# A change to a kernel

A Trainium2 kernel in raw Bass. Each change is traced through the code before it is run; then its result is given, and at the end why.

## The inputs

From the reference program:

~~~python
D_MODEL = 1024
BATCH = 1
SEQ = 256
DEPTH = 2
HEAD_DIM = 64
ROPE_THETA = 10000.0
RMS_EPS = 1e-6
QBLK = 128
NEG_INF = -1e30
GRID_W = 64
NA_HEADS = 8
NA_ROWS = 8
NA_COLS = 16
NA_WIDTH = NA_HEADS * HEAD_DIM
MLA_HEADS = 8
MLA_Q_RANK = 256
MLA_KV_RANK = 128
MLA_NOPE = 64
MLA_ROPE = 32
MLA_V = 64
DIL_PAIRS = ((128, 1), (512, 4), (2048, 16))
DIL_GROUPS = len(DIL_PAIRS)
DIL_HEADS = D_MODEL // HEAD_DIM
D_FF = 4 * D_MODEL
N_EVEN = (DEPTH + 1) // 2
N_ODD = DEPTH // 2
EVEN_IN = 3 * NA_WIDTH + MLA_Q_RANK + MLA_KV_RANK + MLA_ROPE
EVEN_MIX = NA_WIDTH + MLA_HEADS * MLA_V
ODD_IN = DIL_GROUPS * 3 * DIL_HEADS * HEAD_DIM
ODD_MIX = DIL_HEADS * HEAD_DIM
DEPTH_2 = 1
LRU_WIDTH = 512
LRU_HEADS = 8
LRU_HEAD_DIM = LRU_WIDTH // LRU_HEADS
LRU_CONV = 4
LRU_C = 8.0
MOBA_HEADS = 8
MOBA_HEAD_DIM = 64
MOBA_WIDTH = MOBA_HEADS * MOBA_HEAD_DIM
MOBA_BLOCK = 256
MOBA_TOPK = 3
MOBA_Q_CHUNK = 16
MEM_LEN = 256
XATTN_HEADS = 4
XATTN_HEAD_DIM = 128
N_BRANCH = 3
FFN_CONV = 3
def setup_inputs(seed=0):
    out = dict(first_inputs(seed))
    for name, value in second_inputs(seed + 1).items():
        if name != "x":
            out[name + "_2"] = value
    return out
def setup_inputs(seed=0):
    import zlib
    import numpy as np
    out = dict(_drawn_inputs(seed))
    spreads = {}
    factors = {'ev_q_norm': 4.441,
     'ev_kv_norm': 2.824,
     'mix_norm_gain_2': 3.376,
     'lru_b_a_2': 30.812,
     'lru_b_x_2': 8.0,
     'mem_norm_gain_2': 8.0,
     'ffn_norm_gain_2': 4.158,
     'ffn_conv_b_2': 5.937,
     'final_norm_gain_2': 8.071,
     'lru_conv_b_2': 3.485}
    for name, (base, spread) in spreads.items():
        noise = np.random.default_rng([zlib.crc32(name.encode()), seed]).standard_normal(out[name].shape)
        drawn = base * np.exp(spread * noise) if base else spread * noise
        out[name] = __import__('jax').numpy.asarray(drawn.astype(out[name].dtype))
    for name, factor in factors.items():
        out[name] = (out[name] * factor).astype(out[name].dtype)
    return out
~~~

## The kernel

This version passes the check below. Parts that the changes do not touch are left out, as marked.

~~~python
import numpy as np
import concourse.bass as bass
from concourse import mybir
from contextlib import ExitStack
F32 = mybir.dt.float32
F32R = mybir.dt.float32r
ALU = mybir.AluOpType
ACT = mybir.ActivationFunctionType
AX = mybir.AxisListType
P = 128
S = 256
D = 1024
# ... lines 13 to 21 left out
    at, out = 0, {}
# ... lines 23 to 65 left out
class Tally:
# ... lines 67 to 70 left out
    def tell(self, sem, *events, by=1):
        n = self.count[sem.name] = self.count.get(sem.name, 0) + by
        for event in events:
            if self.rehearsing:
                assert event not in self.value, event
                self.value[event] = sem, n
            assert self.value[event] == (sem, n), event
        return sem, by
    def at(self, event):
        return self.value.get(event, (None, 0)) if self.rehearsing else self.value[event]
# ... lines 81 to 83 left out
class Once:
    def __init__(self, engine):
        self.engine, self.seen = engine, {}
    def wait_ge(self, sem, value):
        if sem is not None and self.seen.get(sem.name, 0) < value:
            self.seen[sem.name] = value
            self.engine.wait_ge(sem, value)
BLEND = ([("gate", j) for j in range(8)] + [("branch", 0), ("gate", 8), ("branch", 1), ("gate", 9), ("branch", 2), ("gate", 10),
                                            ("gate", 11), ("branch", 3), ("branch", 4), ("branch", 5)])
def weight_plan(A):
    plan = []
    def add(name, w, k0, kc, c0, cols, split=True):
# ... lines 96 to 109 left out
        for half in range(2):
# ... lines 111 to 153 left out
NA, MLA, DIL, MOBA, XA_ = "na", "mla", "dil", "moba", "xa"
# ... lines 155 to 192 left out
UQ, UKV = 8, 9
# ... lines 194 to 197 left out
def build(nc, A, out):
    with ExitStack() as ctx:
        def sb(name, shape, dtype=F32):
            return ctx.enter_context(nc.sbuf_tensor(name, shape, dtype))
        def sem(name):
            return ctx.enter_context(nc.semaphore(name))
        vat, nvec = columns(VECS)
        fat, nfvec = columns(FVECS)
        raw, wlo = [], []
        for i in range(RAW):
            with nc.sbuf_tensor(f"raw{i}", [P, 2048], F32) as t:
                raw.append(t)
            wlo.append(sb(f"wlo{i}", [P, 2048], F32R))
# ... lines 211 to 217 stand in the diff
        MK = sb("MK", [P, 4, S])
        MV = sb("MV", [P, 2, 512])
        SN = sb("SN", [P, 3, 512])
        PT = sb("PT", [P, 3, 512])
        TA = [sb(f"TA{i}", [P, 512]) for i in range(2)]
        TB = [sb(f"TB{i}", [P, 512]) for i in range(2)]
        SQ = sb("SQ", [P, 3, 512])
        rows_ = TA[0][:, 0:384].rearrange("p (k n) -> p k n", k=3)
        stat = sb("stat", [P, 3, 8])
        RS = sb("RS", [P, 2, 264])
        ones = sb("ones", [P, P])
        ident = sb("ident", [P, P])
        namask = sb("namask", [P, 64])
        V = sb("V", [P, nvec])
        FV = sb("FV", [P, nfvec])
        lru = sb("lru", [P, 40])
        GG = sb("GG", [P, 8])
        ps = [ctx.enter_context(nc.psum_tensor(f"ps{i}", [P, 512], F32)) for i in range(8)]
        s_product, s_score, s_turn, s_value = sem("s_product"), sem("s_score"), sem("s_turn"), sem("s_value")
        s_whi, s_xhi, s_act_out, s_exp, s_square, s_root, s_act = (sem(n) for n in (
            "s_whi", "s_xhi", "s_act_out", "s_exp", "s_square", "s_root", "s_act"))
        s_wlo, s_xlo, s_dve_out, s_max, s_soft, s_sum, s_dve = (sem(n) for n in (
# ... lines 240 to 249 stand in the diff
        assert len(plan) == SLABS
        bank_of, released = {}, {UQ: ["qpw"], UKV: [("product", "vm", 1)]}
        def f32(ap):
            return ap.bitcast(F32)
        def pair(ap):
            return ap.rearrange("p (m t) -> p m t", m=2)
        def twice(r):
            return r.unsqueeze(1).broadcast_to([P, 2, S])
        def big(at, n, *shape):
            v = BIG[:, at:at + n]
# ... lines 260 to 266 left out
        def gain(name, c):
            return V[:, vat[name] + c:vat[name] + c + 1]
        def fcol(name, c):
            return FV[:, fat[name] + c:fat[name] + c + 1]
        def raw_of(n):
            _, _, kc, cols, _ = plan[n]
            return raw[n % RAW][:, 0:kc * cols].rearrange("p (c n) -> p c n", c=kc)
        def whi_of(n):
            _, _, kc, cols, _ = plan[n]
            return whi[split_at(n) % PARTS][:, 0:kc * cols].rearrange("p (c n) -> p c n", c=kc)
        def wlo_of(n):
            _, _, kc, cols, _ = plan[n]
            return wlo[n % RAW][:, 0:kc * cols].rearrange("p (c n) -> p c n", c=kc)
        def split(n):
            return n < SLABS and plan[n][4]
        def pooled(n):
            name = plan[n][0]
            if name == "w1":
                return plan[n - 3][0] != "w1"
            if name == "branch":
                return sum(p[0] == "branch" for p in plan[:n]) > 1
            return name in ("out2", "in2", "fg")
        def ahead_of(n):
            return [1, 2] if n == 0 else [n + 2] if n + 2 < SLABS else []
        def acc(slot):
            return SQ[:, slot, :]
        xrow = big(0, 2048, 2)
# ... lines 294 to 304 stand in the diff
        knw = big(7680, 512, 8)
        qnw = big(9216, 1024).rearrange("p (c h d) -> p c h d", c=2, h=8)
        qrw = big(10240, 512).rearrange("p (c h d) -> p c h d", c=2, h=8)
        qpw = big(10752, 512).rearrange("p (c h d) -> p c h d", c=2, h=8)
        uqv = raw_of(UQ).rearrange("p c (h d) -> p c h d", h=8)
        ukvv = raw_of(UKV)[:, 0, :].rearrange("p (h d) -> p h d", h=8)
        MH, ML = part(HL, 0, 8), part(HL, 2048, 8)
        kw = [(OH if a == 0 else OL)[:, :, :].rearrange("p a n -> p (a n)").rearrange("p (c s r d) -> p c s r d", c=8, s=2, r=4)
              for a in range(2)]
        mrow = [MK[:, :, :].rearrange("p a n -> p (a n)"), MV[:, :, :].rearrange("p a n -> p (a n)")]
        QKV = [[big(4608 * par + 512 * n, 512) for n in range(9)] for par in range(3)]
# ... lines 316 to 319 left out
        QB, KB, VB = big(2048, 1024, 4), big(3072, 1024, 4), big(4096, 1024, 2)
        QX, GT = big(5120, 1024, 4), big(6144, 6144, 24)
        XC, AR, UI, UM = (big(12288 + 1024 * n, 1024, 4) for n in range(4))
# ... lines 323 to 327 left out
        MG = big(14336, 2048, 8)
# ... lines 329 to 331 left out
        WIDE = {"odd": ("product", "down", 0, 3, 1), "even2": ("product", "down", 1, 3, 1)}
        def x_ready(stage):
            return [(XH[:, c, :], XL[:, c, :], ("xhi", stage, c), ("xlo", stage, c)) for c in range(8)]
# ... lines 335 to 338 left out
        def o_ready(first):
            def last(c):
                return {EVEN: c, ODD: 8 + 2 * c + 1, LAST: 24 + c}[first]
            return [(OH[:, c, :], OL[:, c, :], ("ohi", last(c)), ("olo", last(c))) for c in range(8)]
        def y_ready():
# ... lines 344 to 349 stand in the diff
        def tensor(pe):
            once = Once(pe)
            used, turn_no = [None] * 8, [0]
            def bank(use):
                i = turn_no[0] % 8
                turn_no[0] += 1
                if used[i] is not None:
                    once.wait_ge(*at(("taken", *used[i])))
                used[i] = use
                bank_of[use] = i
                return ps[i]
            def product(to, l, r, event=None, first=True, last=True, late=False):
                n = len(l)
                terms = [(c, a, b) for c in range(n) for a, b in ((0, 0), (1, 0), (0, 1))]
                if late:
                    terms = [(c, a, b) for a, b in ((0, 0), (0, 1), (1, 0)) for c in range(n)]
                for k, (c, a, b) in enumerate(terms):
                    once.wait_ge(*at(l[c][2 + a]))
                    once.wait_ge(*at(r[c][2 + b]))
                    m = pe.matmul(to, l[c][a], r[c][b], start=first and k == 0, stop=last and k == 3 * n - 1)
                if event is not None:
                    m.then_inc(*tell(s_product, event))
            def features(n, x, late=False):
                b = bank(("slab", n))
# ... lines 374 to 379 stand in the diff
                    xt = [(h[:, t * P:t * P + P], l[:, t * P:t * P + P], mh, ml) for h, l, mh, ml in x]
                    product(b[:, t * S:t * S + S], xt, w_ready(n, len(x), 0, S), ("product", "slab", n) if t else None)
                released[n] = [("product", "slab", n)]
            def sums(name, slot, n=2, cols=False, dilated=False):
                a = acc(2 if dilated else slot)
                b = bank(("root", name))
# ... lines 386 to 389 left out
                if cols:
# ... lines 391 to 394 left out
                m.then_inc(*tell(s_product, ("product", "root", name)))
            def turn_in(use, src, loaded, c2):
                b = bank(use)
                once.wait_ge(*at("ident"))
                once.wait_ge(*at(loaded))
                for c in range(2):
                    for t in range(2):
                        cc = 2 * c2 + c
                        m = pe.transpose(b[:, c * S + t * P:c * S + t * P + P], src[t][:, cc * P:(cc + 1) * P], ident[:, :])
                m.then_inc(*tell(s_product, ("product", *use)))
            def score_parts(u):
# ... lines 406 to 416 left out
                if kind == DIL:
                    (hb, j, t), found = dilated_of(n), []
                    p0 = 64 * (j % 2)
                    for g, (a, k0, w) in enumerate([(0, 0, 256), (256, t * P, 128), (384, t * P, 128)]):
                        q, k = (pair(QKV[hb % 3][3 * g + i])[p0:p0 + 64, j // 2, :] for i in range(2))
# ... lines 422 to 473 left out
            def values(g):
                b = bank(("value", g))
# ... lines 476 to 478 left out
                for k in range(len(parts[members(g)[0]])):
                    for u in members(g):
                        v, (lo, hi), (a, z), start, stop = parts[u][k]
                        p0, n, _, _ = place_of(u)
                        m = pe.matmul(b[p0:p0 + n, a:z], v, PT[:, u % 3, lo:hi], start=start, stop=stop)
# ... lines 484 to 491 left out
            def project(n, x, k, half):
                for j in (2 * half, 2 * half + 1):
                    b = bank(("onto", n, j))
                    for m in range(2):
                        product(b[:, m * S:(m + 1) * S], w_ready(n, 2, (2 * j + m) * P, P), x[2 * k:2 * k + 2],
                                ("product", "onto", n, j) if m else None)
                released[n] = [("product", "onto", n, 3)]
            def down(name, n0, x):
                ns = len(x) // 8
                for j in range(4):
                    b = [bank(("down", name, j, m)) for m in range(2)]
                    for s in range(ns):
                        n = n0 + ns * j + s
                        for m in range(2):
                            event = ("product", "down", name, j, m) if s == ns - 1 else ("weights", n) if m else None
                            product(b[m][:, 0:S], w_ready(n, 8, m * P, P), x[8 * s:8 * s + 8], event, first=s == 0, last=s == ns - 1)
                        released[n] = [event]
            def mlp(layer, norm, slot):
                for j in range(16):
                    features(W1[layer] + j, x_ready(f"mlp{layer}"))
                    if j == 0:
                        sums(norm, slot)
                down(layer, W2[layer], h_ready(layer, 32))
            b = bank(("mixgain",))
            once.wait_ge(*at("mixrows"))
# ... lines 517 to 527 stand in the diff
                once.wait_ge(*at("vec"))
                pe.transpose(b[:, 0:n], rows_[0:n, k, :], ident[0:n, 0:n]).then_inc(*tell(s_product, ("product", "vec", k)))
            def latent_kv():
                b = bank(("slab", 4))
                product(b[:, 0:S], w_ready(4, 8, 0, P), x, ("product", "slab", 4))
                released[4] = [("product", "slab", 4), ("kw", 1)]
                sums("nq", 1)
            def rotary_key():
                b = bank(("kr",))
                for s in range(2):
                    w = [(*(kw[a][:, c, s].rearrange("p r d -> p (r d)") for a in range(2)), ("kw", 0), ("kw", 1)) for c in range(8)]
                    product(b[:, s * S:s * S + S], w, x, ("product", "kr") if s else None)
                sums("nk", 1, n=1)
            def latent_queries():
                for j in range(2):
                    b = bank(("qn", j))
# ... lines 544 to 550 left out
                    mm.then_inc(*tell(s_product, ("product", "qn", j)))
                for j in range(2):
                    b = bank(("qr", j))
# ... lines 554 to 558 left out
                    mm.then_inc(*tell(s_product, ("product", "qr", j)))
            def latent_keys():
                for j in range(2):
                    b = bank(("kn", j))
# ... lines 563 to 568 left out
                    mm.then_inc(*tell(s_product, ("product", "kn", j)))
                for t in range(2):
                    b = bank(("vm", t))
                    once.wait_ge(*at(("raw", UKV)))
                    pe.matmul(b[:, :], CK[:, 0, t * P:(t + 1) * P], ukvv[:, :, 64:128], start=True, stop=True).then_inc(
                        *tell(s_product, ("product", "vm", t)))
# ... lines 575 to 632 left out
            def lru_gate(n):
                for j in range(2):
# ... lines 635 to 642 left out
                    mm.then_inc(*tell(s_product, ("product", "lru", n, j)))
# ... lines 644 to 693 left out
            def rows_out(j):
                b = bank(("rows", j))
                once.wait_ge(*at(("gained", j)))
# ... lines 697 to 699 left out
                m.then_inc(*tell(s_product, ("product", "rows", j)))
# ... lines 701 to 716 left out
            m.then_inc(*tell(s_product, ("product", "last")))
            rows_out(3)
        def scalar(act):
            once = Once(act)
            temp = [None]
            def high(n):
                if not split(n):
                    return
                before = split_at(n) - PARTS
                if before >= 0:
                    for event in released.get(before if before < 8 else before + 2, ()):
                        once.wait_ge(*at(event))
                once.wait_ge(*at(("raw", n)))
                act.activation(whi_of(n), raw_of(n), ACT.Copy, scale=1.0).then_inc(*tell(s_whi, ("whi", n)))
            def ahead(n):
                for k in ahead_of(n):
                    high(k)
# ... lines 734 to 753 left out
            def gained(stage, c, g, *ready):
                for event in ready:
                    once.wait_ge(*at(event))
                act.activation(XH[:, c, :], XT[:, c, :], ACT.Copy, scale=g).then_inc(*tell(s_xhi, ("xhi", stage, c)))
            def gained_dilated(stage, c, g, *ready):
# ... lines 759 to 763 left out
                m.then_inc(*tell(s_xhi, ("xhi", stage, c)))
            def take(use, ready=()):
                once.wait_ge(*at(("product", *use)))
                for event in ready:
                    once.wait_ge(*at(event))
                return ps[bank_of.get(use, 0)]
# ... lines 770 to 774 left out
            def exponentials(u):
                biased = kind_of(u)[0] in (NA, DIL, MOBA)
                src = SN[:, u % 3, :] if biased else ps[bank_of.get(("score", u), 0)]
# ... lines 778 to 780 left out
                for k, (lo, hi) in enumerate(parts_of(u)):
                    m = act.activation(SN[:, u % 3, lo:hi], src[:, lo:hi], ACT.Exp, bias=stat[:, u % 3, k:k + 1],
                                       scale=-1.0 if biased else 1.0, accum_out=stat[:, u % 3, 2 + k:3 + k])
                m.then_inc(*tell(s_exp, ("exp", u), *(() if biased else [("taken", "score", u)])))
            def probs(u):
# ... lines 786 to 789 left out
                act.activation(PT[:, u % 3, 0:w], ps[bank_of.get(("turn", u), 0)][:, 0:w], ACT.Copy, scale=1.0).then_inc(
                    *tell(s_act_out, ("probs", u), ("taken", "turn", u)))
            def outputs(g):
                _, _, c, (t0, t1) = place_of(members(g)[0])
                h, v = OH[:, c, t0:t1], ps[bank_of.get(("value", g), 0)][:, 0:t1 - t0]
# ... lines 795 to 797 left out
                act.activation(h, v, ACT.Copy, scale=1.0).then_inc(*tell(s_xhi, ("ohi", g)))
# ... lines 799 to 805 left out
            def mlp(layer, norm, slot, follow):
                for j in range(16):
# ... lines 808 to 810 left out
                    b = take(("slab", W1[layer] + j), [("hlo", layer, j - 2)] if j > 1 else ())
# ... lines 812 to 814 left out
                    act.activation(HH[:, 512 * j:512 * j + 512], TB[j % 2][:, :], ACT.Copy, scale=1.0).then_inc(
                        *tell(s_xhi, ("hhi", layer, j)))
                    if layer == 1 and j == 0:
                        once.wait_ge(*at("lam min"))
                        act.activation(L[1], L[0], ACT.Exp).then_inc(*tell(s_act, "lam exp"))
                for j in range(4):
# ... lines 821 to 836 stand in the diff
            tokens_out(2, lambda t: VA[:, t, 0:256], r0c, ("root", "n0"))
            def memory_high(c2):
                v = pair(take(("mem", c2), [("taken", "vm", 1), "qr", ("taken", "vec", 1)])[:, :])
                for c in (2 * c2, 2 * c2 + 1):
                    act.activation(MH[:, c, :], v[:, c % 2, :], ACT.Copy, scale=gain("memg", c)).then_inc(*tell(s_xhi, ("mhi", c)))
            def memory_square(c2):
                square("mem", 1, c2, pair(ps[bank_of.get(("mem", c2), 0)][:, :]), ("mlo", 2 * c2 + 1), ("taken", "mem", c2),
                       after="ck")
            for s in range(19):
# ... lines 846 to 858 left out
                if s == 4:
                    ahead(8)
                    for j in range(2):
                        b = take(("qn", j))
                        act.activation(QN[:, 2 * j:2 * j + 2, :], pair(b[:, :]), ACT.Copy, scale=96.0 ** -0.5).then_inc(
                            *tell(s_act_out, ("taken", "qn", j)))
                if s == 5:
                    ahead(9)
                    for j in range(2):
                        b = take(("kn", j))
                        act.activation(KN[:, 2 * j:2 * j + 2, :], pair(b[:, :]), ACT.Copy, scale=1.0).then_inc(
                            *tell(s_act_out, ("taken", "kn", j)))
                    for t in range(2):
                        b = take(("vm", t))
                        act.activation(VM[:, t, :], b[:, :], ACT.Copy, scale=1.0).then_inc(*tell(s_act_out, ("taken", "vm", t)))
# ... lines 874 to 897 left out
            act.dma_start(dmask, A["c_dmask"]).then_inc(*tell(s_dmask, by=16))
            act.dma_start(ropef, A["c_ropef"]).then_inc(*tell(s_dmask, "dmask", by=16))
            swaps = [0]
            def odd_slab(hb, i):
                n, (g, w) = SLAB_ODD + 9 * hb + i, ORDER[i]
                ahead(n)
                dst = QKV[hb % 3][i]
# ... lines 905 to 914 left out
                act.activation(TA[k][:, :], b[:, :], ACT.Copy, scale=1.0).then_inc(*tell(s_act_out, ("copied", n)))
# ... lines 916 to 945 left out
            def lru_gate(n):
                dst, bl = ((AR, "ba"), (UI, "bx"))[n]
# ... lines 948 to 953 left out
            for n in range(12):
# ... lines 955 to 975 left out
                if n == 9:
                    once.wait_ge(*at("lru ratio"))
                    act.activation(UM, UM, ACT.Sqrt, scale=2.0).then_inc(*tell(s_act, "lru root"))
            def gate(j):
                ahead(BLENDS + BLEND.index(("gate", j)))
            def branch(i):
                n, half = i // 2, i % 2
                ahead(BLENDS + BLEND.index(("branch", i)))
                if n == 2:
                    for j in range(2):
                        q = 2 * half + j
                        once.wait_ge(*at(("merged", q)))
                        act.activation(GH[:, 2 * q:2 * q + 2, :], MG[:, 2 * q:2 * q + 2, :], ACT.Copy, scale=1.0).then_inc(
# ... lines 989 to 994 left out
            for s in range(15):
# ... lines 996 to 1011 left out
                if s == 3:
                    once.wait_ge(*at("lru y"))
                    act.activation(YH, XC, ACT.Copy, scale=1.0).then_inc(*tell(s_xhi, "yhi"))
# ... lines 1015 to 1024 left out
            def ffn_high(j):
                once.wait_ge(*at(("ffn z", j)))
                act.activation(HH[:, 512 * j:512 * j + 512], TB[j % 2][:, :], ACT.Copy, scale=1.0).then_inc(*tell(s_xhi, ("hhi", 2, j)))
# ... lines 1028 to 1037 left out
            def rows_out(j):
                b = take(("rows", j))
                act.activation(orow[:, :, 256 * j:256 * j + 256], pair(b[:, :]), ACT.Copy, scale=1.0).then_inc(
# ... lines 1041 to 1056 left out
            act.activation(orow[:, 0, 0:512], orow[:, 0, 0:512], ACT.Copy, scale=RS[:, 1, 0:1]).then_inc(*tell(s_act, ("row", 0, 0)))
        def vector(dve):
            once = Once(dve)
            def low(n):
                if not split(n) or pooled(n):
                    return
                once.wait_ge(*at(("raw", n)))
                once.wait_ge(*at(("whi", n)))
                dve.tensor_tensor(wlo_of(n), raw_of(n), f32(whi_of(n)), ALU.subtract).then_inc(*tell(s_wlo, ("wlo", n)))
            def ahead(n):
                for k in ahead_of(n):
                    low(k)
# ... lines 1069 to 1074 left out
            def take(use, ready=()):
                once.wait_ge(*at(("product", *use)))
                for event in ready:
                    once.wait_ge(*at(event))
                return ps[bank_of.get(use, 0)]
# ... lines 1080 to 1089 left out
            def gained(stage, c, g):
                once.wait_ge(*at(("xhi", stage, c)))
                dve.scalar_tensor_tensor(out=XL[:, c, :], in0=XT[:, c, :], scalar=g, in1=f32(XH[:, c, :]), op0=ALU.mult,
                                         op1=ALU.subtract).then_inc(*tell(s_xlo, ("xlo", stage, c)))
            def gained_dilated(stage, c, g):
                once.wait_ge(*at(("xhi", stage, c)))
# ... lines 1096 to 1100 left out
            def biased(u):
                kind, n = kind_of(u)
                if kind == NA:
                    once.wait_ge(*at(("nb", n // 4)))
# ... lines 1105 to 1111 left out
            def maxima(u):
# ... lines 1113 to 1118 left out
                if kind in (NA, DIL, MOBA):
                    bias = biased(u)
                    for k, (lo, hi) in enumerate(parts_of(u)):
                        m = dve.tensor_tensor_reduce(out=SN[:, u % 3, lo:hi], in0=b[:, lo:hi], in1=bias(lo),
                                                     scale=-0.125 if kind == DIL else -1.0, scalar=3e38, op0=ALU.add, op1=ALU.min,
# ... lines 1124 to 1144 left out
            def outputs(g):
# ... lines 1146 to 1151 left out
                dve.tensor_tensor(l, v, f32(h), ALU.subtract).then_inc(*tell(s_xlo, ("olo", g), ("taken", "value", g)))
# ... lines 1153 to 1161 left out
            def onto(n, j, block):
                b = take(("onto", n, j))
                o = XT[:, 2 * block:2 * block + 2, :]
                dve.tensor_tensor(o, o, pair(b[:, :]), ALU.add).then_inc(*tell(s_dve_out, ("taken", "onto", n, j)))
                once.wait_ge(*at(("taken", "onto", n, j)))
            def onto_natural(n, j):
                b = take(("onto", n, j))
# ... lines 1169 to 1173 left out
            def down(name, n0, ns, factor, j):
                for s in range(ns):
                    ahead(n0 + ns * j + s)
                for m in range(2):
                    o, t = XT[:, 2 * j + m, :], TA[m][:, 0:S]
                    b = take(("down", name, j, m))
                    dve.tensor_tensor(t, b[:, 0:S], factor, ALU.mult).then_inc(*tell(s_dve_out, ("taken", "down", name, j, m)))
# ... lines 1181 to 1183 left out
            def mlp(layer, norm, slot, follow, beside):
                r = RS[:, slot, 0:S]
                for j in range(16):
# ... lines 1187 to 1196 left out
                    dve.tensor_tensor(HL[:, 512 * j:512 * j + 512], z, f32(HH[:, 512 * j:512 * j + 512]), ALU.subtract).then_inc(
                        *tell(s_xlo, ("hlo", layer, j)))
                    beside(j)
                once.wait_ge(*at(("square root", norm)))
                for j in range(4):
                    down(layer, W2[layer], 4, r, j)
                    follow(j)
# ... lines 1204 to 1219 stand in the diff
            def first_queries(j):
                b = take(("slab", 5 * j))
                for m in range(2):
                    i = dve.scalar_tensor_tensor(out=QA[:, 2 * j + m, :].rearrange("p (r c) -> p r c", c=64),
                                                 in0=turned(b[:, m * S:m * S + S]), scalar=0.125, in1=turned(r0),
                                                 op0=ALU.mult, op1=ALU.mult)
                i.then_inc(*tell(s_dve_out, ("taken", "slab", 5 * j)))
            def first_keys(j):
# ... lines 1228 to 1234 stand in the diff
            ahead(1)
            first_keys(0)
            ahead(2)
            for k, dst, n in ((0, V[:, 16:nvec], nvec - 16), (1, FV[:, :], nfvec)):
                b = take(("vec", k))
                dve.tensor_copy(dst, b[:, 0:n]).then_inc(*tell(s_dve_out, ("taken", "vec", k)))
            once.wait_ge(*at(("taken", "vec", 1)))
            def latent_kv():
                ahead(4)
                b = take(("slab", 4))
                dve.tensor_tensor(CK[:, 0, :], b[:, 0:S], r0, ALU.mult).then_inc(*tell(s_dve_out, ("taken", "slab", 4)))
                mean("nq", 1, 2)
                inverse("nq", 1)
                for c in range(2):
                    i = dve.scalar_tensor_tensor(out=CQ[:, c, :], in0=CQ[:, c, :], scalar=gain("qn", c), in1=RS[:, 1, 0:S],
                                                 op0=ALU.mult, op1=ALU.mult)
                i.then_inc(*tell(s_dve, "cq"))
            def rotary_key():
                t = TA[1]
                b = take(("kr",), ["roper"])
# ... lines 1255 to 1263 left out
                dve.scalar_tensor_tensor(out=CK[:, 0, :], in0=CK[:, 0, :], scalar=gain("kvn", 0), in1=RS[:, 1, 0:S],
                                         op0=ALU.mult, op1=ALU.mult).then_inc(*tell(s_dve, "ck"))
            def latent_rotary():
                for j in range(2):
                    r = TB[j][:, :]
                    b = take(("qr", j), ["roper"])
# ... lines 1270 to 1274 left out
            def memory_low(c2):
                v = pair(ps[bank_of.get(("mem", c2), 0)][:, :])
                once.wait_ge(*at(("mhi", 2 * c2 + 1)))
                for c in (2 * c2, 2 * c2 + 1):
                    dve.scalar_tensor_tensor(out=ML[:, c, :], in0=v[:, c % 2, :], scalar=gain("memg", c), in1=f32(MH[:, c, :]),
                                             op0=ALU.mult, op1=ALU.subtract).then_inc(*tell(s_xlo, ("mlo", c)))
                if c2:
                    add_square("mem", 1, c2, c2 == 3)
            def memory(j):
# ... lines 1284 to 1287 left out
                if j < 2:
                    b = take(("slab", MEM[j]))
                    dve.tensor_tensor(MK[:, 2 * j:2 * j + 2, :], pair(b[:, :]), twice(RS[:, 1, 0:S]), ALU.mult).then_inc(
                        *tell(s_dve_out, ("taken", "slab", MEM[j])))
            for s in range(19):
                attend(EVEN, 16, s)
                if s == 0:
                    ahead(3)
                    b = take(("slab", 3))
                    dve.tensor_tensor(CQ, pair(b[:, :]), twice(r0), ALU.mult).then_inc(*tell(s_dve_out, ("taken", "slab", 3)))
# ... lines 1298 to 1334 left out
            def rotate():
# ... lines 1336 to 1339 left out
                dst = QKV[hb % 3][3 * g + w]
                once.wait_ge(*at(("sine", k)))
                once.wait_ge(*at(("taken", "slab", SLAB_ODD + 9 * hb + 3 * g + w)))
                dve.tensor_tensor(dst, dst, TB[k % 2][:, :], ALU.add).then_inc(*tell(s_dve, ("odd", hb, g, w), ("rotated", k)))
            def odd_slab(hb, i):
# ... lines 1345 to 1359 left out
                dve.tensor_tensor(pair(QKV[hb % 3][i]), pair(b[:, :]), twice(RP[:, 0:S]), ALU.mult).then_inc(
# ... lines 1361 to 1428 left out
            def scaled(n, dst, by=1.0):
                b = take(("slab", n), ["both"])
                dve.scalar_tensor_tensor(out=dst, in0=pair(b[:, :]), scalar=by, in1=twice(R), op0=ALU.mult, op1=ALU.mult).then_inc(
# ... lines 1432 to 1437 left out
                dve.tensor_tensor(rb, b[:, 0:S + 2], ra, ALU.mult).then_inc(*tell(s_dve_out, ("taken", "root", "n5")))
# ... lines 1439 to 1445 left out
                dve.tensor_tensor(rb, rb, ra, ALU.mult).then_inc(*tell(s_dve, "both"))
                once.wait_ge(*at("both"))
            def conv(c):
# ... lines 1449 to 1451 left out
                dve.tensor_scalar(XC[:, c, :], XA[:, c, :], w(3), gain("cb", c), ALU.mult, ALU.add).then_inc(*tell(s_dve, ("tap", c, 3)))
# ... lines 1453 to 1457 left out
            def restart(c0):
# ... lines 1459 to 1461 left out
                m.then_inc(*tell(s_dve, ("restart", c0)))
# ... lines 1463 to 1477 left out
            def lru_scan(c0):
# ... lines 1479 to 1481 left out
                m.then_inc(*tell(s_dve, *(["lru h"] if c0 else [])))
            for n in range(12):
# ... lines 1484 to 1489 left out
                else:
                    j, which = (n - 4) // 4, (n - 4) % 4
                    if which != 2:
                        dst, by = ((QB, 0.125), (KB, 1.0), None, (QX, 128.0 ** -0.5))[which]
# ... lines 1494 to 1511 left out
            def branch(i):
                n, half = i // 2, i % 2
                ahead(BLENDS + BLEND.index(("branch", i)))
                once.wait_ge(*at(("gates", n)))
                for j in range(2):
                    q = 2 * half + j
                    b = take(("branch", i, j))
                    dst, g = MG[:, 2 * q:2 * q + 2, :], GT[:, 8 * n + 2 * q:8 * n + 2 * q + 2, :]
                    if n == 0:
                        dve.tensor_tensor(dst, pair(b[:, :]), g, ALU.mult).then_inc(*tell(s_dve_out, ("taken", "branch", i, j)))
# ... lines 1522 to 1524 left out
                    dve.tensor_tensor(t, pair(b[:, :]), g, ALU.mult).then_inc(*tell(s_dve_out, ("taken", "branch", i, j)))
                    once.wait_ge(*at(("taken", "branch", i, j)))
                    dve.tensor_tensor(dst, dst, t, ALU.add).then_inc(*tell(s_dve, ("blended", i, j), *([("merged", q)] if n == 2 else [])))
                    if n == 2:
                        once.wait_ge(*at(("merged", q)))
                        once.wait_ge(*at(("ghi", q)))
                        dve.tensor_tensor(GL[:, 2 * q:2 * q + 2, :], dst, f32(GH[:, 2 * q:2 * q + 2, :]), ALU.subtract).then_inc(
                            *tell(s_xlo, ("glo", q)))
            gate(0)
            for s in range(15):
# ... lines 1535 to 1551 left out
                if s == 4:
                    once.wait_ge(*at("lru y"))
                    once.wait_ge(*at("yhi"))
                    dve.tensor_tensor(YL, XC, f32(YH), ALU.subtract).then_inc(*tell(s_xlo, "ylo"))
# ... lines 1556 to 1567 left out
            def ffn_conv(j):
                y, s0 = pair(TA[j % 2][:, :]), pair(gv[j % 2])
                b = take(("slab", FF + 2 * j))
                dve.tensor_tensor(s0, pair(b[:, :]), twice(r6), ALU.mult).then_inc(*tell(s_dve_out, ("taken", "slab", FF + 2 * j)))
# ... lines 1572 to 1591 left out
            def ffn_low(j):
                once.wait_ge(*at(("ffn z", j)))
                once.wait_ge(*at(("hhi", 2, j)))
                dve.tensor_tensor(HL[:, 512 * j:512 * j + 512], TB[j % 2][:, :], f32(HH[:, 512 * j:512 * j + 512]), ALU.subtract).then_inc(
# ... lines 1596 to 1609 left out
            for j in range(4):
# ... lines 1611 to 1613 left out
                for c in (2 * j, 2 * j + 1):
                    m = dve.tensor_scalar(XG[:, c, :], XT[:, c, :], gain("fin2", c), None, ALU.mult)
                m.then_inc(*tell(s_dve, ("gained", j)))
            b = take(("last",))
# ... lines 1618 to 1627 left out
        def gpsimd(pool):
            once = Once(pool)
            def low(n):
                if not split(n) or not pooled(n):
                    return
                once.wait_ge(*at(("raw", n)))
                once.wait_ge(*at(("whi", n)))
                pool.tensor_tensor(wlo_of(n), raw_of(n), f32(whi_of(n)), ALU.subtract).then_inc(*tell(s_pool_wlo, ("wlo", n)))
            def ahead(n):
                for k in ahead_of(n):
                    low(k)
            def add_square(norm, slot, i, done=False):
                once.wait_ge(*at(("squared", norm, i)))
                if i > 1:
                    once.wait_ge(*at(("summed", norm, i - 1)))
# ... lines 1643 to 1658 stand in the diff
                pool.tensor_copy(kw[a][:, :, 0], v.unsqueeze(2).broadcast_to([P, 8, 4, 32]))
                for s in range(2):
                    m = pool.tensor_copy(kw[a][:, :, 1, :, 16 * s:16 * s + 16],
                                         v[:, :, 16 - 16 * s:32 - 16 * s].unsqueeze(2).broadcast_to([P, 8, 4, 16]))
                m.then_inc(*tell(s_pool, ("kw", a)))
            once.wait_ge(*at(("raw", UQ)))
# ... lines 1665 to 1668 left out
            once.wait_ge(*at(("raw", UKV)))
# ... lines 1670 to 1677 left out
            def odd_slab(hb, i):
# ... lines 1679 to 1683 left out
                z = pair(TB[k % 2][:, :])
# ... lines 1685 to 1697 left out
            for n, nm in enumerate(("lru_w_a_2", "lru_w_x_2")):
                wv = A[nm][0].rearrange("(c a) i j -> a i c j", a=2)
                for a in range(2):
                    pool.dma_start(wab[64 * a:64 * a + 64, n, :, :], wv[a]).then_inc(
                        *tell(s_lruw, *(["lruw"] if n == a == 1 else []), by=16))
# ... lines 1703 to 1705 left out
            pool.dma_start(alibi, A["c_alibi"]).then_inc(*tell(s_alibi, "alibi", by=16))
# ... lines 1707 to 1731 left out
        def sync(sp):
            once = Once(sp)
            def load(n):
                if n >= RAW:
                    for event in released.get(n - RAW, ()):
                        once.wait_ge(*at(event))
                sp.dma_start(raw_of(n), plan[n][1]).then_inc(*tell(s_raw[n % RAW], ("raw", n), by=16))
            def vec(k, row, src, *events):
                row -= 0 if k else 16
                sp.dma_start(rows_[row:row + src.shape[0], k, :], src).then_inc(*tell(s_vec, *events, by=16))
            def cols_of(src):
# ... lines 1743 to 1752 stand in the diff
                            ("memg", A["mem_norm_gain_2"][0]), ("ffng", A["ffn_norm_gain_2"][0]),
                            ("fin2", A["final_norm_gain_2"]), ("qn", A["ev_q_norm"][0]), ("kvn", A["ev_kv_norm"][0]),
                            ("cb", A["lru_conv_b_2"][0]), ("lam", A["lru_lambda_2"][0])):
                vec(0, vat[nm], cols_of(src))
            vec(0, vat["mlp0"], A["norm_mlp"].rearrange("l (c p) -> (l c) p", p=P))
            vec(0, vat["cw"], A["lru_conv_w_2"][0].rearrange("k (c p) -> (k c) p", p=P))
            vec(0, vat["ba"], A["lru_b_a_2"][0].rearrange("(c a) j -> c (a j)", a=2))
# ... lines 1760 to 1767 stand in the diff
                sp.dma_start(mrow[t], A["mem_2"][0, t * P:(t + 1) * P, :]).then_inc(*tell(s_mem, *(["mem"] if t else []), by=16))
            for n in range(5, SLABS):
                load(n)
            for t in range(2):
                for q in range(2):
                    once.wait_ge(*at(("row", t, q)))
                    sp.dma_start(out[0, t * P:(t + 1) * P, 512 * q:512 * q + 512], orow[:, t, 512 * q:512 * q + 512]).then_inc(
                        *tell(s_out, *(["out"] if t == q == 1 else []), by=16))
# ... lines 1776 to 1817 left out
~~~

## The check

Each version is built for the chip and then run in the instruction-level simulator with its race detector on. The run must end, and the outputs must be finite and agree with the reference within bounds. A version can fail by a data race, a semaphore race, a deadlock, NaN or inf, wrong values, a read of memory that it has not written, or a refusal by the build. The simulator fills memory that was never written with NaN and refuses most reads of bytes that still belong to an earlier tile. The race detector takes semaphore waits and drains, with what follows from them, as order. Queue order serves between TensorE's matmuls and transposes, except in the row-tile case below; on another engine it does not order a compute instruction's write after an earlier compute instruction's read, whatever the distance. It also counts as data races, when nothing orders them, two engines on one PSUM bank and 32-partition quadrant, reads included; two matmuls from different row tiles of one tiling mode into one bank and quadrant; and two Pool instructions in which different Q7 cores both read or both write the same 16 partitions, the cores being counted from each operand's start partition. A wait on an engine's compute instruction covers its earlier compute instructions. Most reads of SBUF or PSUM bytes last written under another tensor's name are refused, padding included.

## Change 1, to the kernel above

~~~diff
--- before.py
+++ after.py
@@ -211,7 +211,10 @@
         whi = [sb(f"whi{i}", [P, 2048], F32R) for i in range(PARTS)]
         XT = sb("XT", [P, 8, S])
         XH, XL = sb("XH", [P, 8, S], F32R), sb("XL", [P, 8, S], F32R)
-        OH, OL = sb("OH", [P, 8, S], F32R), sb("OL", [P, 8, S], F32R)
+        OH = sb("OH", [P, 8, S], F32R)
+        with nc.sbuf_tensor("BW", [P, 8, 219], F32) as BW:
+            pass
+        OL = sb("OL", [P, 8, S], F32R)
         with nc.sbuf_tensor("BIG", [P, 16384], F32) as BIG:
             pass
         HH, HL = sb("HH", [P, 8192], F32R), sb("HL", [P, 8192], F32R)
@@ -240,10 +243,10 @@
             "s_wlo", "s_xlo", "s_dve_out", "s_max", "s_soft", "s_sum", "s_dve"))
         s_pool_wlo, s_pool_sum, s_pool = sem("s_pool_wlo"), sem("s_pool_sum"), sem("s_pool")
         s_raw = [sem(f"s_raw{i}") for i in range(RAW)]
-        s_bias = [sem(f"s_bias{i}") for i in range(2)]
+        s_x = [sem(f"s_x{i}") for i in range(2)]
         s_swap = [sem(f"s_swap{i}") for i in range(2)]
-        s_x, s_mem, s_vec, s_roper, s_namask, s_lruw, s_out, s_ident, s_dmask, s_alibi, s_mix = (sem(n) for n in (
-            "s_x", "s_mem", "s_vec", "s_roper", "s_namask", "s_lruw", "s_out", "s_ident", "s_dmask", "s_alibi", "s_mix"))
+        s_bias, s_half, s_mem, s_vec, s_roper, s_namask, s_lruw, s_out, s_ident, s_dmask, s_alibi, s_mix = (sem(n) for n in (
+            "s_bias", "s_half", "s_mem", "s_vec", "s_roper", "s_namask", "s_lruw", "s_out", "s_ident", "s_dmask", "s_alibi", "s_mix"))
         tally = Tally()
         tell, at = tally.tell, tally.at
         plan = weight_plan(A)
@@ -294,11 +297,10 @@
         roper = big(8192, 1024)
         NB = BIG[:, 12288:16384].rearrange("p (t h i k) -> p t h i k", t=2, h=8, i=4)
         rpb = A["ev_rpb"]
-        def bias_loads(n):
-            for r in range(4):
-                dst = NB[64 * (r % 2):64 * (r % 2) + 64, r // 2]
-                for h in range(4 * n, 4 * n + 4):
-                    yield dst[:, h], bass.AP(rpb.tensor, rpb.offset + h * 465 + (7 - r) * 31 - 48, [[1, 64], [31, 4], [1, 64]])
+        def bias_rows(r):
+            return bass.AP(rpb.tensor, rpb.offset + (5 - r) * 31 - 48, [[1, 64], [465, 8], [1, 219]])
+        def bias_windows(a, n):
+            return [BW[:, h, 62 - 62 * a:62 - 62 * a + 157] for h in range(4 * n, 4 * n + 4)]
         QA, KA, VA = big(0, 1024, 4), big(1024, 1024, 4), big(2048, 1024, 2)
         CQ, CK, KR, QR = big(3072, 512, 2), big(3584, 256, 1), big(3840, 256), big(4096, 512, 2)
         QN, KN, VM = big(4608, 1024, 4), big(5632, 1024, 4), big(6656, 1024, 2)
@@ -344,6 +346,10 @@
             return [(YH[:, c, :], YL[:, c, :], "yhi", "ylo") for c in range(4)]
         def g_ready():
             return [(GH[:, c, :], GL[:, c, :], ("ghi", c // 2), ("glo", c // 2)) for c in range(8)]
+        def w_halves(n, c0, cols):
+            hi, lo = whi_of(n), wlo_of(n)
+            return [(hi[:, c, c0:c0 + cols], lo[:, c, c0:c0 + cols], ("whi half", n) if c < 4 else ("whi", n),
+                     ("wlo half", n) if c < 4 else ("wlo", n)) for c in range(8)]
         def w_ready(n, kc, c0, cols):
             hi, lo = whi_of(n), wlo_of(n)
             return [(hi[:, c, c0:c0 + cols], lo[:, c, c0:c0 + cols], ("whi", n), ("wlo", n)) for c in range(kc)]
@@ -374,6 +380,16 @@
                 for m in range(2):
                     product(b[:, m * S:m * S + S], w_ready(n, len(x), m * P, P), x, ("product", "slab", n) if m else None, late=late)
                 released[n] = [("product", "slab", n)]
+            def first_features(x):
+                b, w = bank(("slab", 0)), [w_halves(0, m * P, P) for m in range(2)]
+                order = [(c, a, z, m) for q in (range(4), range(4, 8)) for a, z in ((0, 0), (0, 1)) for c in q for m in range(2)]
+                order += [(c, 1, 0, m) for c in range(8) for m in range(2)]
+                for k, (c, a, z, m) in enumerate(order):
+                    once.wait_ge(*at(w[m][c][2 + a]))
+                    once.wait_ge(*at(x[c][2 + z]))
+                    i = pe.matmul(b[:, m * S:m * S + S], w[m][c][a], x[c][z], start=k < 2, stop=k >= len(order) - 2)
+                i.then_inc(*tell(s_product, ("product", "slab", 0)))
+                released[0] = [("product", "slab", 0)]
             def tokens(n, x):
                 b = bank(("slab", n))
                 for t in range(2):
@@ -517,11 +533,11 @@
             once.wait_ge(*at("ident"))
             pe.transpose(b[:, 0:16], rows_[0:16, 2, :], ident[0:16, 0:16]).then_inc(*tell(s_product, ("product", "mixgain")))
             for c2 in range(4):
-                turn_in(("x", c2), [xrow[:, t, :] for t in range(2)], ("x", 1), c2)
+                turn_in(("x", c2), [xrow[:, t, :] for t in range(2)], ("x", c2 // 2), c2)
             x = x_ready("mix0")
-            features(0, x, late=True)
+            first_features(x)
+            features(1, x, late=True)
             sums("n0", 0, cols=True)
-            features(1, x)
             tokens(2, x)
             for k, n in ((0, nvec - 16), (1, nfvec)):
                 b = bank(("vec", k))
@@ -821,16 +837,24 @@
                     for s in range(4):
                         ahead(W2[layer] + 4 * j + s)
                     follow(j)
+            def first_high(half):
+                c = slice(4 * half, 4 * half + 4)
+                once.wait_ge(*at(("raw half", 0) if half == 0 else ("raw", 0)))
+                act.activation(whi_of(0)[:, c, :], raw_of(0)[:, c, :], ACT.Copy, scale=1.0).then_inc(
+                    *tell(s_whi, ("whi", 0) if half else ("whi half", 0)))
             x0 = [XT[:, 2 * j:2 * j + 2, :] for j in range(4)]
+            once.wait_ge(*at(("taken", "mixgain")))
             for c2 in range(4):
-                if c2 == 3:
-                    high(0)
+                v = pair(take(("x", c2))[:, :])
                 for c in (2 * c2, 2 * c2 + 1):
-                    gained("mix0", c, gain("mix0", c), ("taken", "x", c2), ("taken", "mixgain"))
+                    act.activation(XH[:, c, :], v[:, c % 2, :], ACT.Copy, scale=gain("mix0", c)).then_inc(*tell(s_xhi, ("xhi", "mix0", c)))
+                if c2 % 2:
+                    first_high(c2 // 2)
+            high(1)
             for c2 in range(4):
                 square("n0", 0, c2, x0[c2], ("taken", "x", c2))
+            high(2)
             r0c = RS[:, 0, S:S + 2]
-            ahead(0)
             root("n0", 0, cols=True)
             ahead(1)
             ahead(2)
@@ -1204,16 +1228,26 @@
             dve.memset(ones[:, :], 1.0).then_inc(*tell(s_dve, "ones"))
             b = take(("mixgain",))
             dve.tensor_copy(V[:, 0:16], b[:, 0:16]).then_inc(*tell(s_dve_out, ("taken", "mixgain")))
+            def first_low(half):
+                c = slice(4 * half, 4 * half + 4)
+                once.wait_ge(*at(("whi", 0) if half else ("whi half", 0)))
+                dve.tensor_tensor(wlo_of(0)[:, c, :], raw_of(0)[:, c, :], f32(whi_of(0)[:, c, :]), ALU.subtract).then_inc(
+                    *tell(s_wlo, ("wlo", 0) if half else ("wlo half", 0)))
+            def first_gained(c2):
+                once.wait_ge(*at(("taken", "x", c2)))
+                for c in (2 * c2, 2 * c2 + 1):
+                    gained("mix0", c, gain("mix0", c))
             for c2 in range(4):
                 b = take(("x", c2))
                 dve.tensor_copy(XT[:, 2 * c2:2 * c2 + 2, :], pair(b[:, :])).then_inc(*tell(s_dve_out, ("taken", "x", c2)))
-            once.wait_ge(*at(("taken", "mixgain")))
-            for c2 in range(4):
-                once.wait_ge(*at(("taken", "x", c2)))
-                if c2 == 3:
-                    low(0)
-                for c in (2 * c2, 2 * c2 + 1):
-                    gained("mix0", c, gain("mix0", c))
+                if c2 == 0:
+                    once.wait_ge(*at(("taken", "mixgain")))
+                if c2:
+                    first_gained(c2 - 1)
+            first_gained(3)
+            first_low(0)
+            first_low(1)
+            low(1)
             for i in range(1, 4):
                 add_square("n0", 0, i, i == 3)
             r0 = RS[:, 0, 0:S]
@@ -1228,7 +1262,7 @@
                 b = take(("slab", 5 * j + 1))
                 dve.tensor_tensor(KA[:, 2 * j:2 * j + 2, :], pair(b[:, :]), twice(r0), ALU.mult).then_inc(
                     *tell(s_dve_out, ("taken", "slab", 5 * j + 1)))
-            ahead(0)
+            low(2)
             mean("n0", 0, 8, cols=True)
             inverse("n0", 0, cols=True)
             first_queries(0)
@@ -1643,16 +1677,16 @@
                 pool.tensor_tensor(acc(slot), acc(slot), acc(2), ALU.add).then_inc(
                     *tell(s_pool_sum, ("summed", norm, i), *([("norm", norm)] if done else [])))
             def mask_bias(n):
-                once.wait_ge(*at(("bias", n)))
+                once.wait_ge(*at("bias"))
                 once.wait_ge(*at("namask"))
-                for t in range(2):
-                    v = BIG[:, 12288 + 2048 * t + 1024 * n:12288 + 2048 * t + 1024 * n + 1024].rearrange("p (g k) -> p g k", k=64)
-                    m = pool.tensor_tensor(v, v, namask[:, :].unsqueeze(1).broadcast_to([P, 16, 64]), ALU.add)
+                for a in range(2):
+                    for h, w in zip(range(4 * n, 4 * n + 4), bias_windows(a, n)):
+                        windows = bass.AP(w.tensor, w.offset, [list(w.ap[0]), [31, 4], [1, 64]])
+                        m = pool.tensor_tensor(NB[:, a, h], windows, namask[:, :].unsqueeze(1).broadcast_to([P, 4, 64]), ALU.add)
                 m.then_inc(*tell(s_pool, ("nb", n)))
-            for i, (dst, src) in enumerate(bias_loads(0)):
-                pool.dma_start(dst, src).then_inc(*tell(s_bias[0], *([("bias", 0)] if i == 15 else []), by=16))
             mask_bias(0)
             mask_bias(1)
+            once.wait_ge(*at(("nb", 1)))
             for a, (w, event) in enumerate(((whi_of(4), ("whi", 4)), (wlo_of(4), ("wlo", 4)))):
                 v = f32(w[:, :, 128:160])
                 once.wait_ge(*at(event))
@@ -1743,10 +1777,16 @@
                 return src.rearrange("(c p) -> c p", p=P)
             sp.dma_start(ident[:, :], A["c_ident"]).then_inc(*tell(s_ident, "ident", by=16))
             sp.dma_start(rows_[0:16, 2, :], A["norm_mix"].rearrange("l (c p) -> (l c) p", p=P)).then_inc(*tell(s_mix, "mixrows", by=16))
-            for t in range(2):
-                sp.dma_start(xrow[:, t, :], A["x"][0, t * P:(t + 1) * P, :]).then_inc(*tell(s_x, ("x", t), by=16))
-            for n in range(3):
-                load(n)
+            for h in range(2):
+                for t in range(2):
+                    sp.dma_start(xrow[:, t, 512 * h:512 * h + 512], A["x"][0, t * P:(t + 1) * P, 512 * h:512 * h + 512]).then_inc(
+                        *tell(s_x[h], *([("x", h)] if t else []), by=16))
+            sp.dma_start(raw_of(0)[:, 0:4], plan[0][1][:, 0:4]).then_inc(*tell(s_half, ("raw half", 0), by=16))
+            sp.dma_start(raw_of(0)[:, 4:8], plan[0][1][:, 4:8]).then_inc(*tell(s_raw[0], ("raw", 0), by=16))
+            load(1)
+            load(2)
+            for r in range(2):
+                sp.dma_start(BW[64 * r:64 * r + 64], bias_rows(r)).then_inc(*tell(s_bias, *(["bias"] if r else []), by=16))
             sp.dma_start(namask[:, :], A["c_namask"]).then_inc(*tell(s_namask, "namask", by=16))
             load(3)
             for nm, src in (("fin1", A["norm_final"]), ("mixb", A["mix_norm_gain_2"][0]),
@@ -1760,8 +1800,6 @@
             vec(0, vat["bx"], A["lru_b_x_2"][0].rearrange("(c a) j -> c (a j)", a=2))
             vec(1, fat["fcw"], A["ffn_conv_w_2"][0].rearrange("k (c p) -> (k c) p", p=P))
             vec(1, fat["fcb"], cols_of(A["ffn_conv_b_2"][0]), "vec")
-            for i, (dst, src) in enumerate(bias_loads(1)):
-                sp.dma_start(dst, src).then_inc(*tell(s_bias[1], *([("bias", 1)] if i == 15 else []), by=16))
             load(4)
             sp.dma_start(roper, A["c_roper"]).then_inc(*tell(s_roper, "roper", by=16))
             for t in range(2):
~~~

### Trace

1. The hunks in order.
- Allocation: `BW` [128, 8, 219] fp32 is opened and closed before `OL`, so the two share bytes (7008 of OL's 8192 bytes per partition).
- Semaphores: `s_x` becomes two, `s_bias` one, `s_half` is new.
- `bias_loads` gives way to `bias_rows` (DRAM pattern) and `bias_windows` (slices of `BW`).
- `w_halves`: slab 0 chunks with events "whi half" and "wlo half" for c < 4.
- `first_features`: 48 matmuls into bank ("slab", 0), halves m = 0, 1 interleaved.
- TensorE order: `turn_in` waits on ("x", c2 // 2); `features(1)` moves before `sums("n0")`.
- ScalarE: `XH` is now written from the PSUM banks ("x", c2); `first_high`, `high(1)`, `high(2)` replace `high(0)`, `ahead(0)`.
- VectorE: `first_gained`, `first_low`, `low(1)` are reordered.
- VectorE: `ahead(0)` becomes `low(2)`.
- Pool: `mask_bias` reads `BW`, writes `NB`; its 16 DMAs go; a wait on ("nb", 1) is added.
- Sync: x in four DMAs, slab 0 in two, `BW` in two.
- Sync: the second set of bias DMAs goes.

2. The x loads. `s_x[0]` gets 16 + 16 from columns 0:512 of both token halves, and ("x", 0) = 32; ("x", 1) = 32 on `s_x[1]`. `turn_in` for c2 reads columns (2·c2)·128 up to (2·c2+2)·128: c2 = 0 reads 0:256, c2 = 1 reads 256:512, c2 = 3 reads 768:1024. The index c2 // 2 gives 0, 0, 1, 1, which matches. Each wait is for the full count of its semaphore, so no partial sum can meet it. ("raw half", 0) = 16 on `s_half` and ("raw", 0) = 16 on `s_raw[0]` each have one DMA; "bias" = 32 on `s_bias` is the full count.

3. Banks at the start: ("mixgain",) takes bank 0, ("x", 0..3) take banks 1 to 4, ("slab", 0) bank 5, ("slab", 1) bank 6, ("root", "n0") bank 7. TensorE increments `s_product` to 1 for mixgain and 2, 3, 4, 5 for the x banks.

4. Who reads bank ("x", c2), and is the pair ordered? ScalarE now runs `once.wait_ge(*at(("taken", "mixgain")))`, then `v = pair(take(("x", c2))[:, :])` and `act.activation(XH[:, c, :], v[:, c % 2, :], ACT.Copy, scale=gain("mix0", c))`. `take` with empty `ready` waits only on ("product", "x", c2). VectorE runs `b = take(("x", c2))` and `dve.tensor_copy(XT[:, 2 * c2:2 * c2 + 2, :], pair(b[:, :]))`, also behind ("product", "x", c2) only.
- c2 = 0: ScalarE has seen `s_dve_out` at the mixgain value, which precedes the copy of bank 1. It waits `s_product` ≥ 2 and reads `ps[1]` columns 0:256, then 256:512, on 128 partitions. VectorE waits `s_product` ≥ 2 and reads `ps[1]` columns 0:512. Before that copy VectorE has waited on nothing from ScalarE; its first such wait is ("xhi", "mix0", 0) inside `first_gained(0)`, issued after the copy of bank 2.
- c2 = 1: the same pair on `ps[2]` at `s_product` ≥ 3, before any cross wait.
- c2 = 3: VectorE has waited up to ("xhi", "mix0", 3), which covers banks 1 and 2 only; the reads of `ps[4]` are unordered too.
The removed line carried the order: `gained("mix0", c, gain("mix0", c), ("taken", "x", c2), ("taken", "mixgain"))` read SBUF after the copy. ScalarE's first wait on ("taken", "x", c2) is now in `square`, after all eight reads. The Trainium skill, "PSUM — Partial Sum Buffer", states that two engines on one bank and quadrant collide even when both read, and the check counts it as a data race. Both engines are released by one increment with no wait between them, so this is a race on every schedule.

5. Reuse of banks 1 to 4. `bank` waits on ("taken", "x", c2), which only the VectorE copy signals. Is ScalarE's read covered? Bank 0 goes to `tokens(2)` and bank 1 to ("vec", 0); by then TensorE has waited on ("xhi", "mix0", 7) in `first_features`, which covers all eight ScalarE reads.

6. Accumulation in `first_features`. `start=k < 2`, with m the fastest index: k = 0 writes columns 0:256 with start, k = 1 writes 256:512 with start, both in bank 5 on all four quadrants. The same PSUM page states that a starting matmul clears the written-bits of the whole bank on the quadrants it writes, so that a second open group wipes the first group's bits. k = 1 therefore clears the bits of columns 0:256. k = 2 (c = 1, a = 0, z = 0, m = 0) has no start, finds clear bits and overwrites. The term whi[0]·XH[0] for m = 0 is lost: one of eight main terms in 128 features. k = 3 finds its bits set and adds. The order holds 2·2·4·2 + 16 = 48 = 2·24 terms, so the count is right, but the sum in columns 0:256 is wrong. This comes after step 4, since k = 0 waits on ("xhi", "mix0", 0).

7. Slab 0 halves. `first_high(0)` follows c2 = 1 behind ("raw half", 0); `first_high(1)` follows c2 = 3 behind ("raw", 0). `first_low(0)` waits on ("whi half", 0), which follows the DMA of chunks 0:4, and `first_low(1)` on ("whi", 0). A cycle? `first_gained(0)` waits on ScalarE, whose waits before ("xhi", 7) are mixgain, `s_product` and `s_half`; none depends on later VectorE work. `low(1)` waits on `high(1)`, issued before the squares, and `add_square` comes after. `features(1)` needs ("wlo", 1), signalled before `add_square`; `sums` follows. No cycle among the printed lines.

8. Bias indices. Old window for r_old = 2a + r started at h·465 + (7 − r_old)·31 − 48. New: row base (5 − r)·31 − 48 plus slice start 62 − 62a. For a = 0 this is (7 − r)·31 − 48, for a = 1 it is (5 − r)·31 − 48; both agree. The window reaches 3·31 + 63 = 156 < 157, and 62 + 157 = 219 fits. DRAM range: the lowest is 4·31 − 48 = 76, the highest 107 + 63 + 7·465 + 218 = 3643 < 3720. All Pool operands are SBUF, start at partition 0, and dim 0 keeps `w.ap[0]`.

9. Aliasing of `BW` and `OL`. The two DMAs write every byte of `BW` under its name before "bias". Pool then writes `kw[1]` into `OL`; the new wait on ("nb", 1) places that after the last `BW` read. VectorE's `outputs` writes into `OL` follow `biased`, which waits on ("nb", n // 4); whether ("nb", 1) precedes the first such write depends on lines left out. The removed bias DMAs carried no waits of their own.

10. Weighing. The unordered ScalarE and VectorE reads of `ps[1]` in step 4 are certain and are met within the first instructions. The overwritten term of step 6 is also certain on the PSUM rule but shows only later. Step 9 stays open and comes later still. The forecast is a data race on the bank of ("x", 0).

Verdict before the run: it fails with a data race (chance of passing: 2 in 100).

### Result

The version failed with a data race.

~~~text
PsumBankConflict: PSUM bank conflict (core 0): Activation READ(ps1) and the earlier DVE READ(ps1) both use PSUM bank 1, partitions 0-31, and nothing orders them: the earlier instruction is DVE instruction #3 and engine Activation is only synchronized with DVE instructions through #2.
Prior Instruction I-2231 : DVE TensorCopy wait:S[s_product]>=2 out=[dt.float32@XT_set:[[2048, 128], [1, 512]]] in=[dt.float32@ps1_set:[[512, 128], [1, 512]]]  update:S[s_dve_out]++1
Current Instruction I-719 : ACT Activation wait:S[s_product]>=2 out=[dt.float32r@XH_set:[[2048, 128], [1, 256]]] in=[dt.float32@ps1_set:[[512, 128], [1, 256]], 0, dt.float32@V_set:[[107, 128], [1, 1]], 0] func=ActivationFunctionType.Copy  update:S[s_xhi]++1
~~~

## Why change 1 failed

Another version passed the same check. Against the failing version:

~~~diff
--- before.py
+++ after.py
@@ -300,7 +300,8 @@
         def bias_rows(r):
             return bass.AP(rpb.tensor, rpb.offset + (5 - r) * 31 - 48, [[1, 64], [465, 8], [1, 219]])
         def bias_windows(a, n):
-            return [BW[:, h, 62 - 62 * a:62 - 62 * a + 157] for h in range(4 * n, 4 * n + 4)]
+            v = BW[:, 4 * n, 62 - 62 * a:]
+            return bass.AP(v.tensor, v.offset, [list(v.ap[0]), [219, 4], [31, 4], [1, 64]])
         QA, KA, VA = big(0, 1024, 4), big(1024, 1024, 4), big(2048, 1024, 2)
         CQ, CK, KR, QR = big(3072, 512, 2), big(3584, 256, 1), big(3840, 256), big(4096, 512, 2)
         QN, KN, VM = big(4608, 1024, 4), big(5632, 1024, 4), big(6656, 1024, 2)
@@ -387,7 +388,7 @@
                 for k, (c, a, z, m) in enumerate(order):
                     once.wait_ge(*at(w[m][c][2 + a]))
                     once.wait_ge(*at(x[c][2 + z]))
-                    i = pe.matmul(b[:, m * S:m * S + S], w[m][c][a], x[c][z], start=k < 2, stop=k >= len(order) - 2)
+                    i = pe.matmul(b[:, m * S:m * S + S], w[m][c][a], x[c][z], start=k == 0, stop=k == len(order) - 1)
                 i.then_inc(*tell(s_product, ("product", "slab", 0)))
                 released[0] = [("product", "slab", 0)]
             def tokens(n, x):
@@ -845,9 +846,8 @@
             x0 = [XT[:, 2 * j:2 * j + 2, :] for j in range(4)]
             once.wait_ge(*at(("taken", "mixgain")))
             for c2 in range(4):
-                v = pair(take(("x", c2))[:, :])
                 for c in (2 * c2, 2 * c2 + 1):
-                    act.activation(XH[:, c, :], v[:, c % 2, :], ACT.Copy, scale=gain("mix0", c)).then_inc(*tell(s_xhi, ("xhi", "mix0", c)))
+                    gained("mix0", c, gain("mix0", c), ("taken", "x", c2))
                 if c2 % 2:
                     first_high(c2 // 2)
             high(1)
@@ -1680,9 +1680,8 @@
                 once.wait_ge(*at("bias"))
                 once.wait_ge(*at("namask"))
                 for a in range(2):
-                    for h, w in zip(range(4 * n, 4 * n + 4), bias_windows(a, n)):
-                        windows = bass.AP(w.tensor, w.offset, [list(w.ap[0]), [31, 4], [1, 64]])
-                        m = pool.tensor_tensor(NB[:, a, h], windows, namask[:, :].unsqueeze(1).broadcast_to([P, 4, 64]), ALU.add)
+                    m = pool.tensor_tensor(NB[:, a, 4 * n:4 * n + 4], bias_windows(a, n),
+                                           namask[:, :].unsqueeze(1).unsqueeze(1).broadcast_to([P, 4, 4, 64]), ALU.add)
                 m.then_inc(*tell(s_pool, ("nb", n)))
             mask_bias(0)
             mask_bias(1)
~~~

The change moves ScalarE's source from SBUF to PSUM: `v = pair(take(("x", c2))[:, :])`, then an activation reading `v[:, c % 2, :]`. VectorE still copies the same bank with `dve.tensor_copy(XT[:, 2 * c2:2 * c2 + 2, :], pair(b[:, :]))`. Both `take` calls wait only on ("product", "x", c2), which is `s_product` ≥ 2 for `ps1`. ScalarE's only earlier wait on VectorE is ("taken", "mixgain"), DVE instruction #2; the copy I-2231 is #3, so I-719 is unordered against it.

The rule comes from the Trainium skill, "PSUM — Partial Sum Buffer", and the message agrees: two engines may not use one bank and quadrant at once, reads included. That page reports status 1004 and wrong data for overlapping ScalarE and VectorE reads on trn2, so a chip would be harmed whenever the two reads overlap in time (not run).

The copy also stands in the original kernel, where ScalarE read `XT` behind ("taken", "x", c2). The repair restores `gained("mix0", c, gain("mix0", c), ("taken", "x", c2))`, which removes the PSUM read: a cure.

The second fault, `start=k < 2`, is absent from the passing version. With `start=k == 0`, k = 1 finds clear bits in columns 256:512 and overwrites, and k = 2 adds in 0:256. The second fault was not run.

The trace in hindsight. Step 4 decided it: the bank `ps1`, the value `s_product` ≥ 2, the column ranges 0:256 and 0:512 and the mixgain wait as ScalarE's last order with VectorE all match the message. The lost term of step 6 was not run, but the passing version changes exactly that flag. The doubt of step 9 about VectorE's writes into `OL` is settled for the checker only: the passing version keeps `BW` and the wait on ("nb", 1). Step 5 assumed one bank for `sums`, part of which is left out; the bound 3720 in step 8 was inferred from the stride 465, since the shape of `ev_rpb` is not printed.

To carry over. When a change lets a second engine read a matmul or transpose result straight from PSUM, list every engine that touches that bank and check that one waits on the other's completion; a shared wait on the producer orders neither reader against the other.
